# A change to a kernel

A Trainium2 kernel in Tile. Each change is traced through the code before it is run; then its result is given, and at the end why.

## The inputs

From the reference program:

~~~python
D_MODEL = 2048
BATCH = 1
SEQ = 512
DEPTH = 2
N_MIXERS = 2
GRID_W = 64
N_META = 16
NORM_EPS = 1e-6
ATTN_HEADS = 16
ATTN_KV_HEADS = 8
ATTN_GROUP = ATTN_HEADS // ATTN_KV_HEADS
ATTN_HEAD_DIM = 128
ATTN_WIDTH = ATTN_HEADS * ATTN_HEAD_DIM
ATTN_KV_WIDTH = ATTN_KV_HEADS * ATTN_HEAD_DIM
ATTN_IN = 2 * ATTN_WIDTH + 2 * ATTN_KV_WIDTH
Q_BLOCK = 128
ROPE_THETA = 10000.0
ROPE_AXIS_DIM = ATTN_HEAD_DIM // 2
GLA_HEADS = 4
GLA_KEY_DIM = D_MODEL // 2
GLA_VALUE_DIM = D_MODEL
GLA_HEAD_K = GLA_KEY_DIM // GLA_HEADS
GLA_HEAD_V = GLA_VALUE_DIM // GLA_HEADS
GLA_GATE_RANK = 16
GLA_GATE_NORMALIZER = 16.0
GLA_CHUNK = 64
GLA_IN = 2 * GLA_KEY_DIM + 2 * GLA_VALUE_DIM + 2 * GLA_GATE_RANK
N_ATTN_LAYERS = (DEPTH + 1) // 2
N_GLA_LAYERS = DEPTH // 2
kernel_name = "hybrid_attn_gla_interleaved_encoder"
_drawn_inputs = setup_inputs
def setup_inputs(seed: int = 0) -> dict:
    key = jax.random.key(seed)
    ks = jax.random.split(key, 13)
    f32 = jnp.float32
    nrm = lambda k, shape, scale: jax.random.normal(k, shape, f32) * scale
    return {
        "x": nrm(ks[0], (BATCH, SEQ, D_MODEL), 1.0),
        "meta_tokens": nrm(ks[1], (N_META, D_MODEL), 1.0),
        "pre_norm": 1.0 + nrm(ks[2], (DEPTH, D_MODEL), 0.02),
        "post_norm": 1.0 + nrm(ks[3], (DEPTH, D_MODEL), 0.02),
        "attn_w_in": nrm(ks[4], (N_ATTN_LAYERS, D_MODEL, ATTN_IN), D_MODEL ** -0.5),
        "attn_q_norm": 1.0 + nrm(ks[5], (N_ATTN_LAYERS, ATTN_HEAD_DIM), 0.02),
        "attn_k_norm": 1.0 + nrm(ks[6], (N_ATTN_LAYERS, ATTN_HEAD_DIM), 0.02),
        "attn_w_out": nrm(ks[7], (N_ATTN_LAYERS, ATTN_WIDTH, D_MODEL), ATTN_WIDTH ** -0.5),
        "gla_w_in": nrm(ks[8], (N_GLA_LAYERS, D_MODEL, GLA_IN), D_MODEL ** -0.5),
        "gla_gk_up": nrm(ks[9], (N_GLA_LAYERS, 2, GLA_GATE_RANK, GLA_KEY_DIM), GLA_GATE_RANK ** -0.5),
        "gla_gk_bias": nrm(ks[10], (N_GLA_LAYERS, 2, GLA_KEY_DIM), 0.1),
        "gla_o_norm": 1.0 + nrm(ks[11], (N_GLA_LAYERS, GLA_HEAD_V), 0.02),
        "gla_w_out": nrm(ks[12], (N_GLA_LAYERS, GLA_VALUE_DIM, D_MODEL), GLA_VALUE_DIM ** -0.5),
    }
def setup_inputs(seed=0):
    import zlib
    import numpy as np
    out = dict(_drawn_inputs(seed))
    spreads = {}
    factors = {'attn_k_norm': 2.782, 'gla_o_norm': 4.811}
    for name, (base, spread) in spreads.items():
        noise = np.random.default_rng([zlib.crc32(name.encode()), seed]).standard_normal(out[name].shape)
        drawn = base * np.exp(spread * noise) if base else spread * noise
        out[name] = __import__('jax').numpy.asarray(drawn.astype(out[name].dtype))
    for name, factor in factors.items():
        out[name] = (out[name] * factor).astype(out[name].dtype)
    return out
~~~

## The kernel

This version passes the check below. Parts that the changes do not touch are left out, as marked.

~~~python
import heapq
from itertools import chain
from contextlib import ExitStack
import concourse.bass as bass
import concourse.tile as tile
from concourse import bass_utils, mybir
from concourse.masks import make_identity
from concourse._compat import with_exitstack
F32 = mybir.dt.float32
F32R = mybir.dt.float32r
I32 = mybir.dt.int32
AF = mybir.ActivationFunctionType
ALU = mybir.AluOpType
AX = mybir.AxisListType
PSUM = bass.MemoryType.PSUM
DRAM = bass.MemoryType.DRAM
P = 128
D = 2048
KT = D // P
SEQ = 512
META = 16
T = SEQ + META
HALF = T // 2
EPS = 1e-6
HALVES = ((0, HALF), (HALF, T))
REAL = ((0, SEQ),)
HEADS = 16
KV = 8
# ... lines 29 to 35 stand in the diff
    def after(self, dt, fn):
        self.n += 1
        heapq.heappush(self.heap, (self.t + dt, self.n, fn))
    def pop(self):
        t, _, fn = heapq.heappop(self.heap)
        self.t = max(self.t, t)
        fn()
    def step(self, cost):
        end = self.t + cost
        while self.heap and self.heap[0][0] <= end:
            self.pop()
        self.t = max(self.t, end)
    def drive(self, gen):
        h = {"done": False}
        def go():
            try:
                dt = next(gen)
            except StopIteration:
                h["done"] = True
                return
            self.after(dt, go)
        self.after(0.0, go)
        return h
    def finish(self, *hs):
        while not all(h["done"] for h in hs):
            self.pop()
    def flush(self):
        while self.heap:
            self.pop()
@with_exitstack
def hybrid_encoder(
    ctx: ExitStack,
    tc: tile.TileContext,
    x, meta_tokens, pre_norm, post_norm, attn_w_in, attn_q_norm, attn_k_norm, attn_w_out,
    gla_w_in, gla_gk_up, gla_gk_bias, gla_o_norm, gla_w_out, rope_cos, rope_sin, out,
):
    nc = tc.nc
    V, A, G, PE = nc.vector, nc.scalar, nc.gpsimd, nc.tensor
    clk = Clock()
    def pool(stack, name, bufs=1, **kw):
        return stack.enter_context(tc.tile_pool(name=name, bufs=bufs, reuse_waits="tile", **kw))
    const = pool(ctx, "const")
    scratch = pool(ctx, "scratch", space=DRAM)
    upool = pool(ctx, "upool")
    wpool = pool(ctx, "wpool", 3)
    ps_p = pool(ctx, "ps_p", 3, space=PSUM)
# ... lines 82 to 87 stand in the diff
        A.preload_act_table_set("natural_log_exp_and_others")
    ident = const.tile([P, P], F32, name="ident")
    make_identity(nc, ident)
    ones = const.tile([P, P], F32, name="ones")
    V.memset(ones, 1.0)
    ones_r = const.tile([P, P], F32R, name="ones_r")
    V.tensor_copy(ones_r, ones)
    rows = const.tile([P, P], F32, name="rows")
# ... lines 96 to 99 left out
    def col(i):
        return cols[:, i:i + 1]
    PRE, POST, BIAS, ONORM, QN, KN = 0, 32, 64, 80, 84, 85
    uh = upool.tile([P, KT, T], F32R, name="uh")
    ul = upool.tile([P, KT, T], F32R, name="ul")
    def split(hi, lo, src):
        A.copy(hi, src)
        V.tensor_tensor(lo, src, hi.bitcast(F32), op=ALU.subtract)
    def rsqrt_inplace(t):
        A.activation(t, t, AF.Ln)
        A.activation(t, t, AF.Exp, scale=-0.5)
    def sigmoid(o, g):
        A.activation(o, g, AF.Exp, scale=-1.0)
        A.activation(o, o, AF.Ln, bias=1.0)
        A.activation(o, o, AF.Exp, scale=-1.0)
    def weights(src, ahead=AHEAD, queue=nc.sync, own=None):
        n = src.shape[-1]
        with tc.high_priority(ahead):
            raw = wpool.tile([P, 1024], F32, tag="wraw", name="wraw", bufs=2)
            hi, lo = own or (wpool.tile([P, 1024], F32R, tag="whi", name="whi"),
                             wpool.tile([P, 1024], F32R, tag="wlo", name="wlo"))
            queue.dma_start(out=raw.rearrange("p (k n) -> p k n", n=n), in_=src)
            split(hi, lo, raw)
        return hi.rearrange("p (k n) -> p k n", n=n), lo.rearrange("p (k n) -> p k n", n=n)
    def three(ps, wh, wl, k, a, b, first, last):
        PE.matmul(ps, wh, uh[:, k, a:b], start=first, stop=False)
        PE.matmul(ps, wh, ul[:, k, a:b], start=False, stop=False)
        PE.matmul(ps, wl, uh[:, k, a:b], start=False, stop=last)
    def project(src, c0, parts, evac, last_k=None, ws=None):
        ws = ws or [weights(src[:, k0:k0 + 8, c0:c0 + P]) for k0 in (0, 8)]
        for a, b in parts:
            ps = ps_p.tile([P, 512], F32, tag="pp", name="pp")[:, :b - a]
            for k in range(KT):
                wh, wl = ws[k // 8]
                three(ps, wh[:, k % 8], wl[:, k % 8], k, a, b, k == 0, k == KT - 1)
                clk.step(3 * (b - a + 7) / 2400)
                if last_k and (a, b) == parts[-1]:
                    last_k(k)
            evac(ps, a, b)
    def group(srcs, accs, extra, ahead=AHEAD, halves=0, units=None):
        units = units or {}
        order = [(k, p) for p in (0, 1) for k in range(halves)] + [(k, None) for k in range(halves, KT)]
        for k, part in order:
            for i, (src, c0, n) in enumerate(srcs):
                nk = 1024 // n
                if k % nk == 0 and (i, k // nk) not in units:
                    units[i, k // nk] = weights(src[:, k:k + nk, c0:c0 + n], ahead)
            extra(k, part)
            for ps, i, off, a, b in accs:
                if part is not None and (a, b) != HALVES[part]:
                    continue
                wh, wl = units[i, k // (1024 // srcs[i][2])]
                kk = k % (1024 // srcs[i][2])
                three(ps, wh[:, kk, off:off + P], wl[:, kk, off:off + P], k, a, b, k == 0, k == KT - 1)
                clk.step(3 * (b - a + 7) / 2400)
    T1, T3, T4, T2 = range(0, 4 * HALF, HALF)
    KH = KT // 2
    def combine(th, tl, xs):
        for k in range(KH):
            x = xs[k % len(xs)]
            u = [t[:, k:k + KH + 1:KH].bitcast(F32) for t in (uh, ul)]
            V.tensor_tensor(x.rearrange("p (j t) -> p j t", j=2), *u, op=ALU.add)
            q = x.rearrange("p (j t) -> p j t", j=4)
            V.tensor_tensor(q[:, 0:2], q[:, 1::2], q[:, 0:2], op=ALU.subtract)
            V.tensor_tensor(q[:, 3], q[:, 3], q[:, 0], op=ALU.subtract)
            V.tensor_tensor(q[:, 2], q[:, 2], q[:, 3], op=ALU.subtract)
            split(th[:, k], tl[:, k], x)
            yield 2.4
    def seven(src, c, ys, th, tl, free):
        def quarter(t, i, j):
            with tc.high_priority(AHEAD + 200):
                nc.sync.dma_start(out=t.rearrange("p (k n) -> p k n", n=P),
                                  in_=src[:, j * KH:(j + 1) * KH, c + i * P:c + (i + 1) * P])
            return t
        def parts(raw):
            with tc.high_priority(AHEAD):
                hi = wpool.tile([P, 1024], F32R, tag="whi", name="whi")
                lo = wpool.tile([P, 1024], F32R, tag="wlo", name="wlo")
                split(hi, lo, raw)
# ... lines 179 to 182 left out
        def product(w, b):
            ps = ps_p.tile([P, 512], F32, tag="pp", name="pp")[:, :HALF]
            bh, bl = b
            for k in range(KH):
                PE.matmul(ps, w[0][:, k], bh[:, k], start=k == 0, stop=False)
                PE.matmul(ps, w[0][:, k], bl[:, k], start=False, stop=False)
                PE.matmul(ps, w[1][:, k], bh[:, k], start=False, stop=k == KH - 1)
                clk.step(3 * (HALF + 7) / 2400)
# ... lines 191 to 193 left out
        def of_u(j, n):
            a, b = HALVES[n]
            return [t[:, j * KH:(j + 1) * KH, a:b] for t in (uh, ul)]
        def of_t(o):
            return [t[:, :, o:o + HALF] for t in (th, tl)]
        a11, a21, a22, s, a12, spare = free
        for t, i, j in ((a11, 0, 0), (a21, 1, 0), (a22, 1, 1), (a12, 0, 1)):
            quarter(t, i, j)
        y1, y2 = ys
        l, r = slice(0, HALF), slice(HALF, T)
# ... lines 204 to 207 left out
        A.copy(y1[:, l], product(w, of_u(0, 0)))
# ... lines 209 to 217 left out
        add(y1[:, r], product(parts(a11), of_u(1, 1)), y1[:, r])
        return [spare, a21, a22, s, a12, a11]
    w_in0 = attn_w_in[0].rearrange("(k p) n -> p k n", p=P)
    w_out0 = attn_w_out[0].rearrange("(k p) n -> p k n", p=P)
    w_in1 = gla_w_in[0].rearrange("(k p) n -> p k n", p=P)
    w_out1 = gla_w_out[0].rearrange("(k p) n -> p k n", p=P)
    TOK = [(t, t * P, P if t < 4 else META) for t in range(5)]
# ... lines 225 to 236 stand in the diff
        def evac(ps, a, b):
            A.activation(qw[:, a:b], ps, AF.Copy, scale=wcol)
            A.activation(sq[:, a:b], ps, AF.Square)
        return qw, sq, evac
    def rope(qw, sq, outs, ps_t):
        qs = wk.tile([P, T], F32, tag="qs", name="qs", bufs=1)
        for b in range(4):
            s = b ^ 1
            nc.sync.dma_start(out=qs[b * 32:b * 32 + 32, :], in_=qw[s * 32:s * 32 + 32, :])
        sh = wk.tile([P, T], F32R, tag="sh", name="sh", bufs=1)
        sl = wk.tile([P, T], F32R, tag="sl", name="sl", bufs=1)
        split(sh, sl, sq)
        f = sq
        G.tensor_tensor(qw, qw, cos, op=ALU.mult)
        G.tensor_tensor(qs, qs, sin, op=ALU.mult)
        def late():
            for a, b in HALVES:
                ps = ps_t.tile([P, 512], F32, tag="t", name="ssq")[:, :b - a]
                PE.matmul(ps, ones_r, sh[:, a:b], start=True, stop=False)
                PE.matmul(ps, ones_r, sl[:, a:b], start=False, stop=True)
                V.scalar_tensor_tensor(f[:, a:b], ps, 1.0 / P, erow[:, a:b], op0=ALU.mult, op1=ALU.add)
            rsqrt_inplace(f)
            V.tensor_tensor(qw, qw, qs, op=ALU.add)
            V.tensor_tensor(qw, qw, f, op=ALU.mult)
            for hi, lo, a, b in outs:
                split(hi, lo, qw[:, a:b])
        clk.after(3.7, late)
    def qk_tiles():
        kh = wk.tile([P, T], F32R, tag="kh", name="kh")
        kl = wk.tile([P, T], F32R, tag="kl", name="kl")
        qh = wk.tile([P, 2 * T], F32R, tag="qh", name="qh")
        ql = wk.tile([P, 2 * T], F32R, tag="ql", name="ql")
        outs = ([(kh, kl, 0, T)], [(qh[:, :T], ql[:, :T], 0, T)],
                [(qh[:, Q1:], ql[:, Q1:], 0, SEQ), (qh[:, T:Q1], ql[:, T:Q1], SEQ, T)])
        return (qh, ql, kh, kl), outs
    Q1 = T + META
    st = ExitStack()
    sp = pool(st, "start")
    s2 = pool(st, "start2", 2)
    ps_g = pool(st, "ps_g", space=PSUM)
    ps_t = pool(st, "ps_t", 2, space=PSUM)
    xt = sp.tile([P, 4, D], F32, name="xt")
    xm = sp.tile([META, D], F32, name="xm")
    xs = [xt[:, t] for t in range(4)] + [xm]
    x_v = x[0].rearrange("(t p) d -> p t d", p=P)
    def load_x(c, n):
        nc.sync.dma_start(out=xt[:, :, c:c + n], in_=x_v[:, :, c:c + n])
# ... lines 284 to 290 stand in the diff
        raw, n = ((raw0, P), (raw1, 256))[i]
        c = slice(k * n, (k + m) * n)
        hi, lo = [t[:, c] for t in unit0[i, 0]]
        if i and k == 0:
            G.tensor_copy(hi, raw[:, c])
            G.tensor_tensor(lo, raw[:, c], hi.bitcast(F32), op=ALU.subtract)
        else:
            split(hi, lo, raw[:, c])
# ... lines 299 to 308 left out
    warm = ps_t.tile([P, 512], F32, tag="t", name="warm")
    for _ in range(13):
        PE.matmul(warm[:, :P], ones_r, ones_r, start=True, stop=True)
    accs, banks = [], []
    for i, (si, off) in enumerate(((0, 0), (1, 0), (1, P))):
        for j, (a, b) in enumerate(HALVES):
            n = 2 * i + j
            if n < 3:
                ps = ps_p.tile([P, 512], F32, tag="pp", name="pp")
# ... lines 318 to 320 left out
            accs.append((ps, si, off, a, b))
            banks.append((i, ps, a, b))
    with tc.high_priority():
        ct = accs[-1][0]
        PE.transpose(ct[:, :KT], rows0, ident[:KT, :KT])
        pre0 = sp.tile([P, KT], F32, name="pre0")
        A.copy(pre0, ct[:, :KT])
# ... lines 328 to 333 left out
    def meta():
        mt = ps_t.tile([P, 512], F32, tag="t", name="mt")[:, :KT * META].rearrange("p (k m) -> p k m", m=META)
# ... lines 336 to 341 left out
        V.tensor_tensor(um, h0m, pre0.unsqueeze(2).broadcast_to([P, KT, META]), op=ALU.mult)
# ... lines 343 to 346 left out
    def start_k(k):
        pt = ps_t.tile([P, 512], F32, tag="t", name="pt")
        for t in range(4):
            PE.transpose(pt[:, t * P:(t + 1) * P], xs[t][:, k * P:(k + 1) * P], ident)
        A.activation(uh[:, k, :SEQ], pt, AF.Copy, scale=pre0[:, k:k + 1])
        V.scalar_tensor_tensor(ul[:, k, :SEQ], pt, pre0[:, k:k + 1], uh[:, k, :SEQ].bitcast(F32),
                               op0=ALU.mult, op1=ALU.subtract)
        h0 = s2.tile([P, SEQ], F32, tag="h0", name="h0", bufs=6)
# ... lines 355 to 363 stand in the diff
        xq, total = xs[t][:, c:c + 512], ssq[:n, t, q:q + 1]
        if pt is not None:
            A.activation(pt[:n], xq, AF.Square, accum_out=total)
        else:
            junk = s2.tile([P, 512], F32, tag="junk", name="junk", bufs=1)[:n]
            V.scalar_tensor_tensor(junk, xq, 1.0, xq, op0=ALU.mult, op1=ALU.mult, accum_out=total)
    accs.sort(key=lambda acc: acc[3])
    def start(k, part):
        if part == 1:
            return
        for at, c, n in ((1, 768, 256), (3, 1024, 512), (6, 1536, 512)):
# ... lines 375 to 378 left out
            start_k(0)
            split_w(1, 0, 2)
            split_w(1, 2, 2)
        if k == 4:
            load_rows()
        if k == 2:
            split_w(0, 4, 4)
# ... lines 386 to 404 stand in the diff
    rsqrt_inplace(rcol)
    mrow = [ps_t.tile([P, 512], F32, tag="t", name="mrow") for _ in range(2)]
    for t, c, n in TOK:
        dg = s2.tile([P, P], F32, tag="dg", name="dg", bufs=5)
        V.tensor_scalar(dg, ident, ss[:, t:t + 1], None, op0=ALU.mult)
        PE.matmul(mrow[0][:, c:c + n] if t < 4 else mrow[1][:, :n], ones, dg[:, :n], start=True, stop=True)
    V.tensor_copy(rrow[:, :SEQ], mrow[0])
# ... lines 412 to 428 stand in the diff
    for t in pn_bufs:
        G.memset(t, 0.0)
    vm_bufs = [pb.tile([REP, P], F32R, name=f"vm{i}") for i in range(2)]
    for t in vm_bufs:
        G.memset(t.bitcast(F32), 0.0)
    n_pn = [0]
    def values(g):
        vh = wa.tile([P, 4, P], F32R, tag="vh", name="vh")
# ... lines 437 to 443 stand in the diff
                PE.transpose(ps[:, t * P:(t + 1) * P], vt[:, t * P:(t + 1) * P], ident)
            for t in range(4):
                pst = ps[:, t * P:(t + 1) * P]
                A.activation(vh[:, t, :], pst, AF.Copy, scale=rcol[:, t:t + 1])
                V.scalar_tensor_tensor(vl[:, t, :], pst, rcol[:, t:t + 1], vh[:, t, :].bitcast(F32),
                                       op0=ALU.mult, op1=ALU.subtract)
            pm = ps_t.tile([P, 512], F32, tag="t", name="vpm")[:META, :P]
            PE.transpose(pm, vt[:, SEQ:T], ident)
            rm = rcol[:META, 4:5]
            A.activation(vm[0:META], pm, AF.Copy, scale=rm)
# ... lines 454 to 476 stand in the diff
            PE.matmul(s[:, i], qh, kh[:, a:b], start=True, stop=False)
            PE.matmul(s[:, i], ql, kh[:, a:b], start=False, stop=False)
            PE.matmul(s[:, i], qh, kl[:, a:b], start=False, stop=True)
        mx = wa.tile([P, 1], F32, tag="mx", name="mx")[:n]
        sm = wa.tile([P, 1], F32, tag="sm", name="sm")[:n]
        V.reduce_max(mx, s, axis=AX.XY)
        V.tensor_scalar(mx, mx, -SCALE, None, op0=ALU.mult)
        pn = pn_bufs[n_pn[0] % NP][:n]
        n_pn[0] += 1
        A.activation(pn[:, :T].rearrange("p (a b) -> p a b", a=2), s, AF.Exp, bias=mx, scale=SCALE, accum_out=sm)
# ... lines 487 to 491 left out
    def transposed(pn, n, puts):
        pt = ps_t.tile([P, 512], F32, tag="t", name="pT").rearrange("p (t q) -> p t q", t=4)
        for t in range(4):
            PE.transpose(pt[:, t, :n], pn[:, t * P:(t + 1) * P], ident[:n, :n])
        pm = ps_t.tile([P, 512], F32, tag="t", name="pTm")[:REP]
        PE.transpose(pm[:, :n], pn[:, T:], ident[:n, :n])
        for (ph, pl, pmt), qc, c, m in puts:
            A.copy(ph[:, :, c:c + m], pt[:, :, qc:qc + m])
            V.tensor_tensor(pl[:, :, c:c + m], pt[:, :, qc:qc + m], ph[:, :, c:c + m].bitcast(F32), op=ALU.subtract)
            A.copy(pmt[:, c:c + m], pm[:, qc:qc + m])
            V.tensor_tensor(pmt[64:, c:c + m], pm[64:, qc:qc + m], pmt[64:, c:c + m].bitcast(F32), op=ALU.subtract)
    def p_tiles():
        ph = wa.tile([P, 4, 272], F32R, tag="ph", name="ph")
        pl = wa.tile([P, 4, 272], F32R, tag="pl", name="pl")
        pmt = wa.tile([REP, 272], F32R, tag="pmt", name="pmt")
        return ph, pl, pmt
    def weighted(pts, c, n, vv, o_sb):
        ph, pl, pmt = pts
        vh, vl, vm = vv
# ... lines 511 to 516 left out
        A.copy(o_sb[:, c:c + n], o)
    def attention(qk, vv, o_sb, slot):
        qh, ql, kh, kl = qk
        q0 = (0, Q1)
        todo = []
        for a in range(2):
            pts = [None]
            todo += [(P, q0[a] + t * P, [(pts, 0, t * P, P)], [(pts, 0, 256, a)] if t else [], t == 0)
                     for t in range(2)]
        late = [[None], [None]]
        todo.append((2 * META, SEQ, [(late[a], a * META, 256, META) for a in range(2)], [], True))
        for a in range(2):
            todo += [(P, q0[a] + 256 + t * P, [(late[a], 0, t * P, P)], [(late[a], 256, 272, a)] if t else [], False)
                     for t in range(2)]
        prev = None
        for item in todo + [None]:
            if item is not None:
                n, c, puts, ends, fresh = item
                pn = softmax(n, qh[:, c:c + n], ql[:, c:c + n], kh, kl)
            yield slot / 2
            if prev is not None:
                n_, _, puts_, ends_, fresh_ = prev[0]
                if fresh_:
                    for cell, *_ in puts_:
                        cell[0] = p_tiles()
                transposed(prev[1], n_, [(cell[0], qc, cc, m) for cell, qc, cc, m in puts_])
                for cell, cc, m, a in ends_:
                    clk.after(slot * 1.1, lambda cell=cell, cc=cc, m=m, a=a: weighted(cell[0], cc, m, vv, o_sb[a]))
            yield slot / 2
            prev = (item, pn) if item is not None else None
# ... lines 547 to 569 stand in the diff
    slots.append(wa.tile([P, T], F32, tag="vt", name="ogr", bufs=1))
    NS = len(slots)
    def load_og(k):
        if k < 14:
            nc.sync.dma_start(out=slots[k % NS], in_=og_d[k])
    def reload(k):
        if k < 14:
            og = slots[k % NS]
        else:
            if k == 14:
                clk.finish(att)
            og = o_sb[k - 14]
            V.tensor_tensor(og, og, last_gs[k - 14], op=ALU.mult)
        split(uh[:, k], ul[:, k], og)
# ... lines 584 to 587 left out
    last_gs.append(gate(15, lambda k: reload(k - 10) if 10 <= k < 10 + EARLY else None))
    accs0, banks0 = [], []
    for m in range(2):
        for j, (a, b) in enumerate(HALVES):
            ps = (ps_t.tile([P, 512], F32, tag="t", name="po") if m and j else
                  ps_p.tile([P, 512], F32, tag="pp", name="pp"))[:, :b - a]
            accs0.append((ps, 0, m * P, a, b))
            banks0.append((m, ps, a, b))
    group([(w_out0, 0, 256)], accs0, lambda k, _: reload(k) if k >= EARLY else None)
    l0.close()
# ... lines 598 to 601 left out
    la = ExitStack()
    yp = pool(la, "yp", 2)
    quarters = [yp.tile([P, 4 * HALF], F32, name=f"x{i}", bufs=1) for i in range(2)]
    tr = ExitStack()
    tp = pool(tr, "tp")
    t2 = pool(tr, "t2", 2)
    hs = [tp.tile([P, T], F32, name=f"h{k}") for k in range(KT)]
# ... lines 609 to 621 left out
    def squares(m, ps, a, b):
        A.activation(hs[m][:, a:b], ps, AF.Copy, scale=col(POST + m))
        if m == 0:
            A.activation(acc[:, a:b], ps, AF.Square)
            return
        sq = t2.tile([P, HALF], F32, tag="sq", name="sq")
        A.activation(sq, ps, AF.Square)
        if m < KT - 1:
            G.tensor_tensor(acc[:, a:b], acc[:, a:b], sq, op=ALU.add)
        return sq
    for m, ps, a, b in banks0:
        squares(m, ps, a, b)
    ps0.close()
    ps_g = pool(tr, "ps_g1", space=PSUM)
    ps_t = pool(tr, "ps_t1", space=PSUM)
    def mean_rsqrt(row, parts, a, b):
        ps = ps_t.tile([P, 512], F32, tag="t", name="ssq")[:, :b - a]
        for i, p in enumerate(parts):
# ... lines 640 to 642 left out
    rings = [q[:, i * HALF:(i + 1) * HALF] for q in quarters for i in range(4)]
    def ring():
        rings.append(rings.pop(0))
        return rings[-1]
    def residual(k, a, b):
        h0 = ring()
        nc.sync.dma_start(out=h0, in_=h0_d[k][:, a:b])
        h, hi = hs[k][:, a:b], uh[:, k, a:b]
        V.tensor_tensor(h, h, r0[:, a:b], op=ALU.mult)
        V.tensor_tensor(h, h, h0, op=ALU.add)
        A.activation(hi, h, AF.Copy, scale=col(PRE + KT + k))
        V.scalar_tensor_tensor(ul[:, k, a:b], h, col(PRE + KT + k), hi.bitcast(F32), op0=ALU.mult, op1=ALU.subtract)
    accs1, banks1 = [], []
    for i in range(2):
        for a, b in HALVES:
            ps = ps_g.tile([P, 512], F32, name=f"g{i}{a}")[:, :b - a]
            accs1.append((ps, 0, i * P, a, b))
            banks1.append((i, ps, a, b))
    plr = [(ps_p.tile([P, 512], F32, tag="pp", name="plr")[:, :b - a], a, b) for a, b in HALVES]
    def low_rank(k, part):
        ahead(1)
        for ps, a, b in plr[slice(None) if part is None else slice(part, part + 1)]:
            PE.matmul(ps, wl[:, k, :], uh[:, k, a:b], start=(k == 0), stop=False)
            PE.matmul(ps, wl[:, k, :], ul[:, k, a:b], start=False, stop=(k == KT - 1))
        if part != 0 and k % 4 == 3:
            for i, t in enumerate((2, 3, 4)):
                clk.after(1.2 + 0.8 * i, lambda t=t: token_major(k - 3, t))
    s1 = tp.tile([P, 5, 4], F32, name="s1")
    V.memset(s1, 1.0)
    def token_major(k, t):
        _, c, n = TOK[t]
        turn[0] += 1
        ps = (ps_p.tile([P, 512], F32, tag="pp", name="ht") if turn[0] % 2 and spare[0] else
              ps_t.tile([P, 512], F32, tag="t", name="ht"))[:n]
        for j in range(4):
            PE.transpose(ps[:, j * P:(j + 1) * P], hs[k + j][:, c:c + n], ident)
        hb = t2.tile([P, 512], F32, tag="hb", name="hb", bufs=5)[:n]
        A.activation(hb, ps, AF.Square, accum_out=s1[:n, t, k // 4:k // 4 + 1])
        if t < 4:
            A.copy(hb, ps)
            nc.gpsimd.dma_start(out=h1_d[t][:, k * P:(k + 4) * P], in_=hb)
    turn, spare = [0], [True]
    def evac(ps, a, b):
        sq = squares(m, ps, a, b)
        if m == KT - 1:
            if a == 0:
                clk.after(3.5, lambda: mean_rsqrt(r0, [acc[:, a:b], sq], a, b))
                clk.after(5.0, lambda: side.append(clk.drive(residuals())))
            else:
                clk.after(3.2, lambda: mean_rsqrt(r0, [acc[:, a:b], sq], a, b))
    TAIL, NB = 3, 10
    side = []
    tasks = [(k, a, b) for a, b in HALVES for k in range(KT)]
    def ahead(n):
        for _ in range(n):
            if tasks:
                residual(*tasks.pop(0))
    def residuals():
        for k in range(KT):
            ahead(1)
            yield 0.6
            if k % 4 == 3:
                for t in range(2):
                    clk.after(3.2 + t, lambda k=k, t=t: token_major(k - 3, t))
            yield 0.6
    own = [[tp.tile([P, 1024], F32R, name=f"own{i}{w}") for w in "hl"] for i in range(3)]
    for m in range(2, KT - TAIL):
        project(w_out0, m * P, HALVES, evac)
    kept = {}
    for part in HALVES:
        for m in range(KT - TAIL, KT):
            if m not in kept:
                kept[m] = [weights(w_out0[:, k0:k0 + 8, m * P:(m + 1) * P], own=own.pop(0) if own else None)
                           for k0 in (0, 8)]
            project(w_out0, m * P, (part,), evac, ws=kept[m])
    clk.finish(*side)
    group([(w_in1, 2048, 256)], accs1, low_rank, halves=NB)
    spare[0] = False
    def y_tiles():
        return [yp.tile([P, T], F32, tag=f"y{i}", name=f"y{i}") for i in range(2)]
    ys = y_tiles()
    for i, ps, a, b in banks1:
        A.copy(ys[i][:, a:b], ps)
    lt = r0
    def second_norm():
        V.reduce_sum(r1col, s1, axis=AX.X)
        V.tensor_scalar(r1col, r1col, 1.0 / D, EPS, op0=ALU.mult, op1=ALU.add)
        rsqrt_inplace(r1col)
        rows4 = ps_t.tile([P, 512], F32, tag="t", name="mrow")
# ... lines 732 to 734 left out
            ps = rows4[:, c:c + n] if t < 4 else ps_p.tile([P, 512], F32, tag="pp", name="mrow")[:, :n]
            PE.matmul(ps, ones, dg[:, :n], start=True, stop=True)
        A.copy(r1row[:, :SEQ], rows4)
        A.copy(r1row[:, SEQ:], ps)
        for ps, a, b in plr:
            V.tensor_tensor(lt[:, a:b], ps, r1row[:, a:b], op=ALU.mult)
    def to_dram(n, c, scale, parts):
        y = yp.tile([P, T], F32, tag=f"y{n % 2}", name="y")
        def evac(ps, a, b):
            V.scalar_tensor_tensor(y[:, a:b], ps, scale, r1row[:, a:b], op0=ALU.mult, op1=ALU.mult)
            if (a, b) == parts[-1]:
                nc.gpsimd.dma_start(out=kq_d[n][:, :b], in_=y[:, :b])
        project(w_in1, c, parts, evac)
    clk.after(5.0, second_norm)
    to_dram(0, 1024, 1.0, HALVES)
    for a, b in HALVES:
        ps = ps_t.tile([P, 512], F32, tag="t", name="lrf")[:64, :b - a]
        PE.matmul(ps, fold, lt[:, a:b], start=True, stop=True)
        for d in range(2):
            pd, t = ps[d * 32:d * 32 + 16], lrs[d]
            A.copy(t[0:16, a:b], pd)
            A.copy(t[32:48, a:b], pd)
            V.tensor_tensor(t[64:80, a:b], pd, t[d * 32:d * 32 + 16, a:b].bitcast(F32), op=ALU.subtract)
    tr.close()
    ta = pool(la, "ta")
    sa = pool(la, "sa", 2)
    ps_v = pool(la, "ps_v", 2, space=PSUM)
    th, tl = [ta.tile([P, KH, 4 * HALF], F32R, name=f"t{w}") for w in "hl"]
    quarters += [ta.tile([P, 4 * HALF], F32, name=f"x{i}") for i in range(2, 4)]
    def token_rows(ys, vc):
        c = slice(vc * P, (vc + 2) * P)
        for ts in ((0, 1), (2, 3), (4,)):
            yield 2.5
            ps = ps_v.tile([P, 512], F32, tag="v", name="vps")
            for n, t in enumerate(ts):
                _, a, m = TOK[t]
                for i in range(2):
                    PE.transpose(ps[:m, (2 * n + i) * P:(2 * n + i + 1) * P], ys[i][:, a:a + m], ident)
            for n, t in enumerate(ts):
                m = TOK[t][2]
                st = sa.tile([P, 256], F32, tag="st", name="st", bufs=4)[:m]
                A.activation(st, ps[:m, n * 256:(n + 1) * 256], AF.Copy, scale=r1col[:m, t:t + 1])
                nc.gpsimd.dma_start(out=v_d[t][:m, c], in_=st)
    built = clk.drive(combine(th, tl, quarters))
    clk.drive(token_rows(ys, 0))
    to_dram(1, 1024 + P, 1.0, HALVES)
    to_dram(2, 0, 1.0 / 16, REAL)
    to_dram(3, 4096 + 512, 1.0, REAL)
    clk.finish(built)
    free = [wpool.tile([P, 1024], F32, tag="wraw", name="wraw", bufs=2) for _ in range(2)]
    free += [q[:, :1024] for q in quarters]
    for vc in range(2, 14, 2):
        ys = y_tiles()
        free = seven(w_in1, 2048 + vc * P, ys, th, tl, free)
        clk.drive(token_rows(ys, vc))
    clk.flush()
    la.close()
    l1 = ExitStack()
    ps1 = ExitStack()
# ... lines 794 to 819 left out
    gs = cg.tile([P, 4, SEQ], F32, name="gs")
# ... lines 821 to 824 left out
    def gates(h):
        ur = g2.tile([P, SEQ], F32, tag="gr", name="ur", bufs=1)[:16].rearrange("p (d n) -> p d n", d=2)
        nc.sync.dma_start(out=ur, in_=gla_gk_up[0, :, :, h * 256:(h + 1) * 256].rearrange("d r n -> r d n"))
        yield 4.0
        A.copy(ups[0:16], ur)
        A.copy(ups[64:80], ur)
        V.tensor_tensor(ups[32:48], ur, ups[0:16].bitcast(F32), op=ALU.subtract)
        yield 2.0
        one = ones[:, 0:1].broadcast_to([P, SEQ])
        for d in range(2):
            parts = HALVES if d == 0 else REAL
            n = T if d == 0 else SEQ
            for i in range(2):
                z = g2.tile([P, T], F32, tag="z", name="z", bufs=1)[:, :n]
                e = g2.tile([P, T], F32, tag="e", name="e", bufs=1)[:, :n]
                for a, b in parts:
                    ps = ps_m.tile([P, 512], F32, tag="m", name="pz")[:, :b - a]
                    PE.matmul(ps, ups[:, d, i * P:(i + 1) * P], lrs[d][:, a:b], start=True, stop=True)
                    A.activation(z[:, a:b], ps, AF.Identity, bias=col(BIAS + d * 8 + h * 2 + i))
                    yield 1.8
                A.activation(e, z, AF.Abs)
                A.activation(e, e, AF.Exp, scale=-1.0)
# ... lines 847 to 853 left out
                yield 2.0
# ... lines 855 to 860 left out
    def decayed(src, b, cc, j, sgn, c, n, what):
        full = {"q": 256, "k": P, "km": META}[what]
        e = g2.tile([P, 2, full], F32, tag=f"e{what}", name=f"e{what}", bufs=3 if what == "q" else 2)[:, :, :n]
        if cc is None:
            A.activation(e, b[:, :, c:c + n], AF.Exp, scale=sgn / 16.0)
        else:
            for i in range(2):
                A.activation(e[:, i], b[:, i, c:c + n], AF.Exp, scale=sgn / 16.0,
# ... lines 869 to 879 left out
    def scores(h, slot):
        kf = kfs[h % 2]
        todo = []
        for half in range(2):
            i0 = half * 256
            todo.append((half, "m", 4, i0, 256, True))
            for j in range(4):
                f, b = i0 + 256 > j * P, (j + 1) * P > i0
                lo_i = max(i0, j * P)
                if f:
                    todo.append((half, "f", j, lo_i, i0 + 256 - lo_i, not b))
                if b:
                    todo.append((half, "b", j, i0, min(i0 + 256, (j + 1) * P) - i0, True))
        prev, pend = None, {}
        for item in todo + [None]:
            if item is not None:
                half, d, j, c, n, last = item
                if d == "m":
                    made = (decayed(kf, bf, cf, 4, -1.0, SEQ, META, "km"), decayed(qf, bf, None, 4, 1.0, c, n, "q"))
                    yield 1.5
# ... lines 900 to 903 left out
            yield slot / 2
            if prev is not None:
                (half_, d_, j_, c_, n_, last_), (kk, qq) = prev
                if d_ == "m":
                    ps = ps_s.tile([P, 512], F32, tag="s", name="sm")[:META, :256]
                    matmuls(ps, kk, qq)
                    A.copy(am[half_][0:META], ps)
                    A.copy(am[half_][32:32 + META], ps)
                    V.tensor_tensor(am[half_][64:64 + META], ps, am[half_][0:META].bitcast(F32), op=ALU.subtract)
                else:
# ... lines 914 to 916 left out
                    if last_:
                        f, b = pend.pop("f", None), pend.pop("b", None)
                        src = f if b is None else b
                        if f is not None and b is not None:
                            at = g2.tile([P, 256], F32, tag="at", name="at", bufs=1)
                            if j_ * P == 256 * half_:
                                A.copy(at, f)
                                V.copy_predicated(at[:, :P], mask_b.bitcast(I32), b)
                            else:
                                A.copy(at, b)
# ... lines 927 to 929 left out
            yield slot / 2
            prev = (item, made) if item is not None else None
    def outputs(h, slot):
        for half in range(2):
            i0 = half * 256
            ogs = [g2.tile([P, 2, 256], F32, tag="eq", name="og", bufs=3) for _ in range(2)]
            acc = g2.tile([P, 512], F32, tag="acc", name="acc", bufs=1)
            for d2 in range(2):
                o = ps_o.tile([P, 2, 256], F32, tag="o", name="o")
                for dd in range(2):
# ... lines 940 to 945 left out
                    if dd == 0:
                        yield slot / 2
# ... lines 948 to 950 left out
                else:
                    sq = g2.tile([P, T], F32, tag="e", name="sq", bufs=1)[:, :512]
# ... lines 953 to 963 left out
            for dd in range(4):
                og = ogs[dd // 2][:, dd % 2]
# ... lines 966 to 971 left out
    def value_tile(h, i):
        vt = g2.tile([P, T], F32, tag="vt", name="vt", bufs=1)
        project(w_in1, 2048 + h * 512 + i * P, HALVES, lambda ps, a, b: A.copy(vt[:, a:b], ps))
        dv = slice(i * P, (i + 1) * P)
        def late():
# ... lines 977 to 994 left out
    def load_v(h):
# ... lines 996 to 1000 left out
        for t in range(0, 5, ts):
            m = TOK[t][2]
            vt = g2.tile([P, T], F32, tag="vt", name="vt", bufs=1)
            if t < 4:
                vt = vt[:, :512].rearrange("p (t n) -> p t n", t=ts)
                nc.gpsimd.dma_start(out=vt, in_=v_d[t:t + ts, :, c].rearrange("t p n -> p t n"))
            else:
                vt = vt[:m, :n]
# ... lines 1009 to 1023 left out
    def gate_tile(h, i, last_k=None):
        gr = g2.tile([P, SEQ], F32, tag="gr", name="gr", bufs=1)
# ... lines 1026 to 1028 left out
    def load_gate(h):
        gr = g2.tile([P, SEQ], F32, tag="gr", name="gr", bufs=1)
# ... lines 1031 to 1058 left out
    for h in range(G_HEADS):
# ... lines 1060 to 1073 left out
        for i in range(1 if h == 1 else 0, 4):
            if h == G_HEADS - 1 and i == 3:
                clk.finish(sc)
                slots1 = [kf[:, i, :SEQ] for kf in kfs for i in range(2)] + [qf[:, 0], qf[:, 1]]
                slots1.append(g2.tile([P, T], F32, tag="z", name="ogr", bufs=1)[:, :SEQ])
                slots1.append(g2.tile([P, T], F32, tag="vt", name="ogr", bufs=1)[:, :SEQ])
# ... lines 1080 to 1108 left out
    banks = [ps_p.tile([P, 512], F32, tag="pp", name="pp") for _ in range(3)]
    banks.append(ps_s.tile([P, 512], F32, tag="s", name="pf"))
# ... lines 1111 to 1125 left out
        A.activation(junk, ps, AF.Square, accum_out=ss[:, t, n:n + 1])
# ... lines 1127 to 1132 left out
        A.activation(r, r, AF.Ln, scale=1.0 / D, bias=eps)
        A.activation(r, r, AF.Exp, scale=-0.5)
# ... lines 1135 to 1138 left out
    for t, ps in enumerate(banks):
# ... lines 1140 to 1143 left out
        token_group(n, banks, evac=finish_token if n == 3 else None)
# ... lines 1145 to 1161 left out
def kernel(**inputs):
# ... lines 1163 to 1171 left out
    for name, a in given:
        arrays[f"in_{name}_dram"] = a
        args.append(nc.dram_tensor(f"in_{name}_dram", a.shape, _mybir.dt.from_np(a.dtype), kind="ExternalInput").ap())
    for i, (shape, dtype) in enumerate(_OUTS):
        dt = _mybir.dt.from_np(_np.dtype(dtype))
        args.append(nc.dram_tensor(f"out_{i}_dram", shape, dt, kind="ExternalOutput").ap())
# ... lines 1178 to 1181 left out
~~~

## The check

Each version is built for the chip and then run in the instruction-level simulator with its race detector on. The run must end, and the outputs must be finite and agree with the reference within bounds. A version can fail by a data race, a semaphore race, a deadlock, NaN or inf, wrong values, a read of memory that it has not written, or a refusal by the build. The simulator fills memory that was never written with NaN and refuses most reads of bytes that still belong to an earlier tile. Tile gives a tile its slot at its first write; tiles of one tag take their slots in the order in which the code first writes them, while other ready work may be reordered; a deadlock over slots is found when the kernel is built. The race detector takes semaphore waits and drains, with what follows from them, as order. Queue order serves between TensorE's matmuls and transposes, except in the row-tile case below; on another engine it does not order a compute instruction's write after an earlier compute instruction's read, whatever the distance. It also counts as data races, when nothing orders them, two engines on one PSUM bank and 32-partition quadrant, reads included; two matmuls from different row tiles of one tiling mode into one bank and quadrant; and two Pool instructions in which different Q7 cores both read or both write the same 16 partitions, the cores being counted from each operand's start partition. A wait on an engine's compute instruction covers its earlier compute instructions. Most reads of SBUF or PSUM bytes last written under another tensor's name are refused, padding included.

## Change 1, to the kernel above

~~~diff
--- before.py
+++ after.py
@@ -29,7 +29,7 @@
 G_HEADS = 4
 SCALE = 128 ** -0.5
 AHEAD = 400
-SLOTS = (2.8, 3.5, 3.5, 3.5, 3.5, 3.5, 3.5, 2.6)
+SLOTS = (2.6, 3.8, 3.8, 3.8, 3.8, 3.8, 3.8, 2.6)
 class Clock:
     def __init__(self):
         self.t, self.n, self.heap = 0.0, 0, []
@@ -82,6 +82,8 @@
     h0_d = scratch.tile([KT, P, T], F32, name="h0_d")
     og_d = scratch.tile([KT, P, T], F32, name="og_d")
     h1_d = scratch.tile([4, P, D], F32, name="h1_d")
+    g_d = scratch.tile([13, P, T], F32, name="g_d")
+    qkv_d = scratch.tile([4, P, T], F32, name="qkv_d")
     kq_d = scratch.tile([4, P, T], F32, name="kq_d")
     v_d = scratch.tile([5, P, D], F32, name="v_d")
     with tc.high_priority():
@@ -225,12 +227,9 @@
     l0 = ExitStack()
     ps0 = ExitStack()
     c0 = pool(l0, "c0")
-    cos = c0.tile([P, T], F32, name="cos")
-    sin = c0.tile([P, T], F32, name="sin")
     rrow = c0.tile([P, T], F32, name="rrow")
     erow = c0.tile([P, T], F32, name="erow")
     rcol = c0.tile([P, 5], F32, name="rcol")
-    wk = pool(l0, "wk0", 2)
     def take(wcol):
         qw = wk.tile([P, T], F32, tag="qw", name="qw")
         sq = wk.tile([P, T], F32, tag="sq", name="sq", bufs=1)
@@ -284,7 +283,7 @@
     raw0, raw1 = [wpool.tile([P, 1024], F32, tag="wraw", name="wraw", bufs=2) for _ in range(2)]
     unit0 = {(i, 0): [wpool.tile([P, 1024], F32R, tag=t, name=t) for t in ("whi", "wlo")] for i in range(2)}
     def load_w(i, k, m, queue=nc.sync):
-        raw, c, n = ((raw0, 2048, P), (raw1, 0, 256))[i]
+        raw, c, n = ((raw0, 4096, P), (raw1, 4096 + P, 256))[i]
         queue.dma_start(out=raw[:, k * n:(k + m) * n].rearrange("p (k n) -> p k n", n=n),
                         in_=w_in0[:, k:k + m, c:c + n])
     def split_w(i, k, m):
@@ -355,9 +354,9 @@
         A.copy(h0, pt)
         nc.gpsimd.dma_start(out=h0_d[k][:, :SEQ], in_=h0)
         if k >= 4 and todo:
+            square(*todo.pop(0), pt)
+        if k >= 8 and todo:
             square(*todo.pop(0), None)
-        if k >= 8 and todo:
-            square(*todo.pop(0), pt)
     todo = [(q, t) for q in range(4) for t in range(5)]
     def square(q, t, pt):
         n, c = TOK[t][2], q * 512
@@ -386,19 +385,17 @@
             meta()
         if k + 1 < KT:
             start_k(k + 1)
-    group([(w_in0, 2048, P), (w_in0, 0, 256)], accs, start, 0, halves=3,
+    group([(w_in0, 4096, P), (w_in0, 4096 + P, 256)], accs, start, 0, halves=3,
           units={(i, 0): [t.rearrange("p (k n) -> p k n", n=n) for t in unit0[i, 0]] for i, n in ((0, P), (1, 256))})
     ct = ps_t.tile([P, 512], F32, tag="t", name="ct")
     PE.transpose(ct[:, :P], rows, ident)
     V.tensor_copy(cols, ct[:, :P])
-    first, first_outs = qk_tiles()
-    def taken(i):
-        qw, sq, evac = take(col(QN if i else KN))
+    for i in range(3):
+        y = s2.tile([P, T], F32, tag="y", name="y", bufs=3)
         for j, ps, a, b in banks:
             if j == i:
-                evac(ps, a, b)
-        return qw, sq
-    head0 = taken(0)
+                A.copy(y[:, a:b], ps)
+        nc.gpsimd.dma_start(out=g_d[i], in_=y)
     V.reduce_sum(ss, ssq, axis=AX.X)
     V.tensor_scalar(ss, ss, 1.0 / D, EPS, op0=ALU.mult, op1=ALU.add)
     V.tensor_copy(rcol, ss)
@@ -412,17 +409,41 @@
     V.tensor_copy(rrow[:, SEQ:], mrow[1][:, :META])
     V.tensor_scalar(erow, rrow, EPS, None, op0=ALU.mult)
     rsqrt_inplace(rrow)
-    nc.sync.dma_start(out=cos, in_=rope_cos)
-    nc.sync.dma_start(out=sin, in_=rope_sin)
-    for i in range(3):
-        rope(*(taken(i) if i else head0), first_outs[i], ps_t)
-        clk.flush()
     st.close()
+    la = ExitStack()
+    yp = pool(la, "yp0", 2)
+    ta = pool(la, "ta0")
+    quarters = [ta.tile([P, 4 * HALF], F32, name=f"x0{i}") for i in range(4)]
+    th, tl = [ta.tile([P, KH, 4 * HALF], F32R, name=f"t0{w}") for w in "hl"]
+    def y_tiles():
+        return [yp.tile([P, T], F32, tag=f"y{i}", name=f"y{i}") for i in range(2)]
+    def to_dram(dst, i, c):
+        y = yp.tile([P, T], F32, tag=f"y{i % 2}", name="y")
+        project(w_in0, c, HALVES, lambda ps, a, b: A.copy(y[:, a:b], ps))
+        nc.gpsimd.dma_start(out=dst[i], in_=y)
+    built = clk.drive(combine(th, tl, quarters))
+    for i, c in enumerate((2048, 0, P, 3072)):
+        to_dram(qkv_d, i, c)
+    clk.finish(built)
+    free = [wpool.tile([P, 1024], F32, tag="wraw", name="wraw", bufs=2) for _ in range(2)]
+    free += [q[:, :1024] for q in quarters]
+    for h in range(3, 13, 2):
+        ys = y_tiles()
+        free = seven(w_in0, 4096 + h * P, ys, th, tl, free)
+        for i in range(2):
+            nc.gpsimd.dma_start(out=g_d[h + i], in_=ys[i])
+    clk.flush()
+    la.close()
+    wk = pool(l0, "wk0", 2)
     pb = pool(l0, "pb0")
     wa = pool(l0, "wa0", 2)
     ps_s = pool(ps0, "ps_s", space=PSUM)
     ps_t = pool(ps0, "ps_t0", 2, space=PSUM)
     ps_o = pool(ps0, "ps_o", space=PSUM)
+    cos = pb.tile([P, T], F32, name="cos")
+    sin = pb.tile([P, T], F32, name="sin")
+    nc.sync.dma_start(out=cos, in_=rope_cos)
+    nc.sync.dma_start(out=sin, in_=rope_sin)
     NP = 3
     REP = 80
     pn_bufs = [pb.tile([P, T + REP], F32, name=f"pn{i}") for i in range(NP)]
@@ -437,7 +458,10 @@
         vl = wa.tile([P, 4, P], F32R, tag="vl", name="vl")
         vm = vm_bufs[g % 2]
         vt = wa.tile([P, T], F32, tag="vt", name="vt", bufs=1)
-        project(w_in0, 3072 + g * P, HALVES, lambda ps, a, b: A.copy(vt[:, a:b], ps))
+        if g == 0:
+            nc.gpsimd.dma_start(out=vt, in_=qkv_d[3])
+        else:
+            project(w_in0, 3072 + g * P, HALVES, lambda ps, a, b: A.copy(vt[:, a:b], ps))
         def late():
             ps = ps_t.tile([P, 512], F32, tag="t", name="vps")
             for t in range(4):
@@ -454,23 +478,52 @@
             A.activation(vm[64:64 + META], pm, AF.Copy, scale=rm)
             V.scalar_tensor_tensor(vm[32:32 + META], pm, rm, vm[0:META].bitcast(F32),
                                    op0=ALU.mult, op1=ALU.subtract)
-        clk.after(1.2, late)
+        clk.after(1.2 if g else 8.0, late)
         return vh, vl, vm
     def qkv(g):
         qk, outs = qk_tiles()
+        vv = values(g) if g == 1 else None
         for i, c in enumerate((2048 + g * P, 2 * g * P, (2 * g + 1) * P)):
             qw, sq, evac = take(col(KN if i == 0 else QN))
             project(w_in0, c, HALVES, evac)
             rope(qw, sq, outs[i], ps_t)
-        return qk, values(g)
-    def gate(h, last_k=None):
-        gr = wa.tile([P, T], F32, tag="gr", name="gr", bufs=1)
-        project(w_in0, 4096 + h * P, HALVES,
-                lambda ps, a, b: V.tensor_tensor(gr[:, a:b], ps, rrow[:, a:b], op=ALU.mult), last_k)
+        return qk, vv or values(g)
+    def first_group(outs):
+        qws = []
+        for i in range(4):
+            if i < 3:
+                qws.append(wk.tile([P, T], F32, tag="qw", name="qw"))
+                nc.gpsimd.dma_start(out=qws[i], in_=qkv_d[i])
+            if i:
+                one_head(qws[i - 1], outs[i - 1], i - 1)
+            yield 3.8
+    def one_head(qw, outs, i):
+        sq = wk.tile([P, T], F32, tag="sq", name="sq", bufs=1)
+        A.activation(sq, qw, AF.Square)
+        A.activation(qw, qw, AF.Copy, scale=col(QN if i else KN))
+        rope(qw, sq, outs, ps_t)
+    def stored_gates(hs, held):
+        yield 6.0
+        for h in hs:
+            gr = wa.tile([P, T], F32, tag="gr", name="gr", bufs=2)
+            nc.gpsimd.dma_start(out=gr, in_=g_d[h])
+            yield 6.0
+            V.tensor_tensor(gr, gr, rrow, op=ALU.mult)
+            gs = silu(gr)
+            yield 4.0
+            og = held[h % 2]
+            V.tensor_tensor(og, og, gs, op=ALU.mult)
+            nc.gpsimd.dma_start(out=og_d[h], in_=og)
+    def silu(gr):
         gs = wa.tile([P, T], F32, tag="gs", name="gs", bufs=2)
         sigmoid(gs, gr)
         G.tensor_tensor(gs, gs, gr, op=ALU.mult)
         return gs
+    def gate(h, last_k=None):
+        gr = wa.tile([P, T], F32, tag="gr", name="gr", bufs=2)
+        project(w_in0, 4096 + h * P, HALVES,
+                lambda ps, a, b: V.tensor_tensor(gr[:, a:b], ps, rrow[:, a:b], op=ALU.mult), last_k)
+        return silu(gr)
     def softmax(n, qh, ql, kh, kl):
         s = ps_s.tile([P, 2, 512], F32, tag="s", name="s")[:n, :, :HALF]
         for i, (a, b) in enumerate(HALVES):
@@ -547,23 +600,29 @@
         yield 0.0
     def o_tiles():
         return [wa.tile([P, T], F32, tag="o", name="o_sb", bufs=4) for _ in range(2)]
-    qk, vv = first, values(0)
+    qk, first_outs = qk_tiles()
+    vv = values(0)
     held = None
     for g in range(KV):
         o_sb = o_tiles()
-        att = clk.drive(attention(qk, vv, o_sb, SLOTS[g]))
+        att = attention(qk, vv, o_sb, SLOTS[g])
+        att = clk.drive(att if g else chain(first_group(first_outs), att))
+        gates = [] if g == 0 else [2 * g - 2, 2 * g - 1]
+        stored = clk.drive(stored_gates([h for h in gates if h < 13], held))
         if g + 1 < KV:
             nxt = qkv(g + 1)
-        gates = [] if g == 0 else [2 * g - 2, 2 * g - 1]
         for h in gates:
+            if h < 13:
+                continue
             gs = gate(h)
             og = held[h % 2]
             V.tensor_tensor(og, og, gs, op=ALU.mult)
             nc.gpsimd.dma_start(out=og_d[h], in_=og)
         if g + 1 < KV:
-            clk.finish(att)
+            clk.finish(att, stored)
             qk, vv = nxt
             held = o_sb
+    clk.finish(stored)
     last_gs = [gate(14)]
     slots = [wk.tile([P, T], F32, tag=tag, name="ogr", **kw) for tag, kw in
              (("qw", {}), ("qw", {}), ("qs", dict(bufs=1)), ("sq", dict(bufs=1)))]
~~~

### Trace

1. Hunks in order.
- `SLOTS`: clock pacing of attention only.
- New DRAM tiles `g_d [13,P,T]` and `qkv_d [4,P,T]`.
- `cos`, `sin` leave `c0`, and the opening of `wk` moves later.
- `load_w`: start columns 2048/0 become 4096/4096+P.
- Squares: the PSUM form moves to k>=4, the `junk` form to k>=8.
- Start group: the same column change; evacuation goes to three `y` tiles of `s2`, then `g_d[0..2]`; the first rope block and its `clk.flush()` go.
- New phase after `st.close()`: pools `yp0`, `ta0`; four projections to `qkv_d`; five `seven` calls to `g_d[3..12]`.
- `values(0)` loads `qkv_d[3]`, with its late part at 8.0; `qkv(1)` calls values first.
- `first_group`, `one_head`, `stored_gates`, `silu`; `gr` gets 2 bufs.
- Main loop chains `first_group` before attention and drives the stored gates.

2. Columns and indices. The start accumulators are (0,0), (1,0), (1,P), so columns 4096, 4096+128, 4096+256: gate heads 0, 1, 2 into `g_d[0..2]`. `range(3, 13, 2)` gives h = 3, 5, 7, 9, 11, each two heads: 3..12. All 13 rows are written once. Consumers: `gates` = 2g-2, 2g-1 for g = 1..7, heads 0..13; those below 13 read `g_d`, 13 is projected, 14 and 15 stay in `last_gs`. `qkv_d` holds columns 2048 (k), 0 and P (q), 3072 (v), matching `one_head`'s `KN` for i=0 and `QN` afterwards. Each DRAM read follows a write of the same tile in the code, so Tile orders it by semaphore.

3. Squares. `todo` has 20 entries; k=4..7 pop one, k=8..15 pop two: 4+16=20, as before. `A.activation(pt[:n], xq, AF.Square, ...)` overwrites `pt` after `A.copy(h0, pt)` and the V read in `start_k`; Tile tracks both. The output is fp32 in PSUM, legal for ScalarE.

4. Space in the new phase. `yp0`: 2 tags x 2 x 2112 = 8448. `ta0`: 4 x 4224 + 2 x 33792 = 84480. `uh`+`ul` 67584, `wpool` 8 x 4096 = 32768, `rrow`+`erow` 4224. Together 197504 bytes plus a few KiB of `const`, below about 208 KiB. In the attention phase `cos`/`sin` only move pool, and growth is one `gr` buffer, 2112 bytes. The printed tiles come to about 202 KB plus `const`; some tiles are unseen, so the total is not exact, and no overflow follows.

5. PSUM. `ps_g` and `ps_t` close with `st`; the new phase uses only `ps_p`, 3 banks. `rope` in `one_head` uses the name `ps_t`, bound to `ps_t0` before any call. `st`, then `la`, close before `wk`, `pb`, `wa` open, so nesting holds.

6. Does the lost flush leave work using `st`'s tiles? The printed start code schedules nothing with `clk.after`; `meta()` and `start_k` are called directly. Some lines of it are left out. The printed lines show no leftover.

7. `seven` reuse. `combine` writes `th`, `tl` before `clk.finish(built)`; its 8 trips x 2.4 = 19.2 fit inside four projections. `free` is two `wraw` tiles plus four `quarters` slices: six names for `a11, a21, a22, s, a12, spare`, and six are returned. No `weights` call takes `wraw` during the loop; the first later one follows the last reads of `free`, so the slots come back without a cycle. `ys` uses `y0`/`y1`, 2 bufs, whose DMA readers are already emitted.

8. First trips of g=0 in clock terms, t0=0. One projection is 32 x 3 x 271/2400 = 10.84. `first_group`: at 0 `qws[0]` loads; at 3.8 `qws[1]` loads and `one_head` 0 runs, late part at 7.5; at 7.6 `qws[2]` loads into `qws[0]`'s slot, after 7.5; `one_head` 1 has its late part at 11.3; `one_head` 2 runs at 11.4, late at 15.1; attention starts at 15.2. `sq`, `qs`, `sh`, `sl` have one buffer each: writes at 3.8, 7.6, 11.4 each follow the preceding late part. `qkv(1)`'s k projection first writes `qw` and `sq` at 10.84 + 5.42 = 16.26, after 15.1. No slot is asked for early here.

9. `vt`, one buffer. `values(0)` loads it, and its reads are emitted at 8.0. `values(1)` first writes the next `vt` at 5.42, so that write is coded before the old tile's reads. Is this a deadlock over slots? The copy waits for the release of the old `vt`, that is for the five transposes. Those need the DMA from `qkv_d[3]`, `ident`, and two `ps_t` slots, whose earlier users are the two `ssq` tiles at 7.5, evacuated by V from `erow` and the matmuls. Nothing there needs the new `vt`. Even if ScalarE kept code order, the copies of `sh` and `qw` it must supply come at 3.8, before 5.42. PE needs one further `pp` bank for the second half, and three exist. The wait has no cycle.

10. g=0 to g=1. Attention ends at 15.2 + 10 x 2.6 = 41.2, before `qkv(1)` ends at 43.36, so `finish` returns with the last rope's late part pending at 47.06. Does g=1's softmax read `qh[:, Q1:]` too soon? Items at 43.36 and 47.16 use head a=0, whose late part ran near 36.2; a=1 starts at 50.96, after 47.06. The next `sq` write is at 48.78, also after. This closes with a margin of several slots.

11. Middle trip. `values(g+1)` now ends the PE work and its late part stays pending 1.2; the next attention's first `weighted` comes several slots later. `stored_gates` takes `held` by value; its first multiply of `og` is at +16, while the last `weighted` follows attention's end by about 2.3. Each `gr`/`gs` pair is used up before two more are requested. `o` has 4 bufs, and `clk.finish(att, stored)` ends the use of `held` before those slots come round.

12. g=7. `gate(13)` writes `gr` at 5.42 and its `gs` at 10.84; stored head 12 takes the other `gr` at 6 and `gs` at 12, used at 16. `clk.finish(stored)` precedes `gate(14)`, so `last_gs` holds two `gs` of two. `og_d[12]` and `og_d[13]` are written before any `load_og`.

13. Operands and values. `one_head` squares `qw` before scaling it in place, matching `take`'s evacuation. All added transfers are plain fp32 DMAs between SBUF and DRAM, no cast. `A.copy` into `y` reads PSUM into SBUF. The gate is raw x `rrow`, then the same sigmoid product. The added Strassen-like path serves only gates, and still with hi/lo products, so its added rounding is small.

14. Weighing. No certain fault was found. The riskiest access is the next `vt` write emitted before `values(0)`'s transposes, closed because those transposes need only the `qkv_d[3]` DMA, `ident` and `ps_t` slots. Residual risks are the attention-phase space total and the left-out lines of the start phase. The forecast is a pass.

Verdict before the run: it passes the check (chance of passing: 75 in 100).

### Result

The version passed the check.

## Why change 1 passed

A near version deadlocked:

~~~text
DeadlockException: Deadlock detected!
Tile qw_2423 (needed by I-2490, InstActivation from kernel.py::237) is waiting for a slot of tag 'qw' (without tag= or offset=, a tile's tag is its name) of pool 'wk0' (bufs=2); all of that tag's slots are held by qw_2441, qw_2443.
Tile gr_5369 (needed by I-5370, InstDMACopy from kernel.py::513) is waiting for a slot of tag 'gr' (without tag= or offset=, a tile's tag is its name) of pool 'wa0' (bufs=2); all of that tag's slots are held by gr_4457, gr_4690.
[cut]
~~~

From that version to this one:

~~~diff
--- before.py
+++ after.py
@@ -483,23 +483,19 @@
     def qkv(g):
         qk, outs = qk_tiles()
+        vv = values(g) if g == 1 else None
         for i, c in enumerate((2048 + g * P, 2 * g * P, (2 * g + 1) * P)):
             qw, sq, evac = take(col(KN if i == 0 else QN))
             project(w_in0, c, HALVES, evac)
             rope(qw, sq, outs[i], ps_t)
-        return qk, values(g)
+        return qk, vv or values(g)
     def first_group(outs):
         qws = []
-        for i in range(3):
-            if i == 2:
-                yield 6.0
-            qws.append(wk.tile([P, T], F32, tag="qw", name="qw"))
-            nc.gpsimd.dma_start(out=qws[i], in_=qkv_d[i])
-            if i == 1:
-                yield 6.0
+        for i in range(4):
+            if i < 3:
+                qws.append(wk.tile([P, T], F32, tag="qw", name="qw"))
+                nc.gpsimd.dma_start(out=qws[i], in_=qkv_d[i])
             if i:
                 one_head(qws[i - 1], outs[i - 1], i - 1)
-        yield 6.0
-        one_head(qws[2], outs[2], 2)
-        yield 4.0
+            yield 3.8
     def one_head(qw, outs, i):
         sq = wk.tile([P, T], F32, tag="sq", name="sq", bufs=1)
~~~

The riskiest spot is tag `qw` (two slots) with tag `sq` (one) in `wk0` during g=0. `first_group` runs inside the steps of `qkv(1)`, so both write these tags.

In the near version the k projection came first. Both stored `qws` loads were emitted at 0, then `evac` wrote its own `qw` at 5.42, before `one_head` 0 at 6.0. The message fits: qw_2423, needed by an InstActivation, waits while qw_2441 and qw_2443 hold both slots. The likely closing edge, which the message does not name, is `sq`. The projection's `sq` is first written before that of `one_head` 0, and its release needs the rope that reads qw_2423. Yet the stored `qw` is freed only after `one_head` 0 has its `sq`. The gr_5369 line is likely downstream.

The pass rests on `vv = values(g) if g == 1 else None`, which puts 10.84 of projection first, and on the 3.8 spacing. The late parts fall at 7.5, 11.3 and 15.1; the projection's first `qw` and `sq` writes fall at 16.26.

The deciding rule is the check's: slots go in the order of first writes in the code. The build refused the near version, so nothing of it reaches a chip; the pass says nothing about one.

The trace in hindsight. The forecast was right. Step 8 decided it: its 10.84, 15.1 and 16.26 recount exactly, and they are what separates this version from the one that deadlocked. Step 9 rightly closed `vt`, a tag whose next write does come before the older tile's reads. Step 14 ranked `vt` above `qw`, though the near run broke on `qw`. One sentence is false: step 10 claims a margin of several slots, but 50.96 less 47.06 is 3.9, about one slot of 3.8, and the next `sq` write at 48.78 follows 47.06 by only 1.72, less than half a slot. The order that step 10 finds still holds. Steps 4 and 6 left unseen tiles and start lines open; the pass settles that the build accepts the space and that no leftover work breaks the check.

To carry over. When a generator that interleaves with projections allocates from the same few-slot tags, list the first writes and last reads of each tag on the clock, and check that no first write comes ahead of a read on which its own slot depends when that read in turn waits, through another tag, for the new tile.
